# A change to a kernel

A Trainium2 kernel in raw Bass. Each change is traced through the code before it is run; then its result is given, and at the end why.

## The inputs

From the reference program:

~~~python
D_MODEL = 1024
BATCH = 1
SEQ = 1024
DEPTH = 1
DEC_BATCH = 1
DEC_SEQ = 64
PAST_LEN = 2048
CHUNK = 64
D_SSM = 512
SSM_GROUP = 16
N_GROUPS = D_SSM // SSM_GROUP
N_STATE = 64
N_HEADS = 8
N_KV_HEADS = 2
HEAD_DIM = 64
D_ATTN = N_HEADS * HEAD_DIM
KV_GROUP = N_HEADS // N_KV_HEADS
ROPE_DIM = HEAD_DIM // 4
ROPE_THETA = 500000.0
IDX_HEADS = 8
IDX_DIM = 64
TOPK_KEYS = 256
Q_BLOCK = 64
N_EXPERTS = 64
MOE_TOPK = 6
D_EXPERT = 256
D_SHARED = 256
ROUTED_SCALE = 2.5
MOE_BLOCK = 128
LN_EPS = 1e-5
ALPHA = (2 * DEPTH) ** 0.25
BETA = (8 * DEPTH) ** -0.25
IN_WIDTHS = (D_SSM, D_ATTN, N_KV_HEADS * HEAD_DIM, N_KV_HEADS * HEAD_DIM,
             IDX_HEADS * IDX_DIM, IDX_DIM, IDX_HEADS, 2 * D_MODEL)
IN_SPLITS = tuple(int(s) for s in np.cumsum(IN_WIDTHS)[:-1])
D_IN = sum(IN_WIDTHS)
kernel_name = "hybrid_s5_dsa_moe_stream_step"
~~~

The reference program's inputs, by name, type and shape:

~~~text
x_prompt: float32 [1, 1024, 1024]
x_sample: float32 [1, 64, 1024]
cache_k: float32 [1, 1, 2048, 2, 64]
cache_v: float32 [1, 1, 2048, 2, 64]
cache_idx_k: float32 [1, 1, 2048, 64]
state_ssm_re: float32 [1, 1, 32, 64]
state_ssm_im: float32 [1, 1, 32, 64]
w_in: float32 [1, 1024, 3912]
ssm_a_re: float32 [1, 32, 64]
ssm_a_im: float32 [1, 32, 64]
ssm_log_dt: float32 [1, 32]
ssm_b_re: float32 [1, 32, 64, 16]
ssm_b_im: float32 [1, 32, 64, 16]
ssm_c_re: float32 [1, 32, 16, 64]
ssm_c_im: float32 [1, 32, 16, 64]
ssm_d: float32 [1, 512]
w_glu: float32 [1, 512, 2048]
w_attn_proj: float32 [1, 512, 1024]
w_out: float32 [1, 1024, 1024]
ln1_g: float32 [1, 1024]
ln1_b: float32 [1, 1024]
w_router: float32 [1, 1024, 64]
router_bias: float32 [1, 64]
w_exp_gu: float32 [1, 64, 1024, 512]
w_exp_down: float32 [1, 64, 256, 1024]
w_sh_gu: float32 [1, 1024, 512]
w_sh_down: float32 [1, 256, 1024]
ln2_g: float32 [1, 1024]
ln2_b: float32 [1, 1024]
~~~

## The kernel

This version passes the check below. Parts that the changes do not touch are left out, as marked.

~~~python
from contextlib import ExitStack
import numpy as np
import concourse.bass as bass
from concourse import mybir
F32, I32, U32 = mybir.dt.float32, mybir.dt.int32, mybir.dt.uint32
ALU, ACT, AX = mybir.AluOpType, mybir.ActivationFunctionType, mybir.AxisListType
P = 128
DM = 1024
SEQ, DEC, PAST = 1024, 64, 2048
T = SEQ + DEC
NT = 9
DK = DM // P
# ... lines 13 to 20 left out
NE, MK, DE = 64, 6, 256
# ... lines 22 to 28 left out
NBP = NB_MAX + 2
# ... lines 30 to 45 left out
        self.fills, self.turn, self.at, self.counts, self.reader = [0] * 8, {}, {}, {}, [None] * 8
# ... lines 47 to 50 left out
        before = [self.reader[b] for b in range(first, first + n)]
        self.at[key] = (first, self.fills[first:first + n])
# ... lines 53 to 58 left out
def layer_program(nc, a, out):
    banks = Banks()
    with ExitStack() as ctx:
# ... lines 62 to 71 left out
        psum = ctx.enter_context(nc.psum_tensor("psum", [P, 8, 512], F32))
        arena = sb("arena", [P, 49792])
        def at(off, *shape):
            n = int(np.prod(shape))
            v = arena[:, off:off + n]
            if len(shape) == 1:
                return v
            names = "abcde"[:len(shape)]
            return v.rearrange(f"p ({' '.join(names)}) -> p {' '.join(names)}",
                               **{c: s for c, s in zip(names[1:], shape[1:])})
# ... lines 82 to 104 left out
        zi = at(44064, 2, 640)
        rel = at(45344, 4, 512)
        cikd = at(47392, 16, P)
        rtmp = at(49440, 4, 10, 8)
        y2 = at(32928, BL, DS)
        y2s = at(37024, BL, DS)
        yT = at(41120, 4, T)
        y64 = at(45472, DS)
        wgs = at(R, 2, 16, P)
        sg = at(R + 4096, 4, 384)
        w_q = at(34816, DK, 768)
        qT = at(41088, 4, T)
        zq = at(45440, 2, 768)
        kT = at(R, NKV, KEYS)
        v_tm = at(30400, 25, P)
        kdup = at(33600, 2, 256)
        ckd = at(46976, 4, 256)
        pr = [at(34816 + 2 * SEQ * j, 2, SEQ) for j in range(3)]
        pr_s = [at(8704, 2, PAST + DEC), at(34816, 2, PAST + DEC)]
        pT = at(33600, 2, 512)
        zeros = at(48512, 512)
        aT = at(45440, 4, T)
        wap = at(8704, 2, 12, P)
        sga = at(8704 + 3072, 4, 384)
        w_o = at(R, DK, DM)
        xre = at(47104, 2, DM)
        x1 = at(34816, NT, DM)
        ln1 = at(44032, 2, DM)
        w_sg = at(8704, DK, 2 * DE)
        w_sd = at(32320, 2, DM)
        w_r = at(12800, DK, NE)
        hsh = at(13312, 2, DE)
        hst = at(48000, 4, P)
        gcol = sb("gcol", [P, 2])
        sb64 = sb("sb64", [P, NE])
        gsum = sb("gsum", [P, 2])
        hshT = at(13824, 2, DE)
        rk = at(14336, NT, NE)
        cnt = at(14912, 4, NE)
        oh = at(49152, MK, NE)
        oh2 = at(34368, MK, NE)
        ewg = [at(15424, DK, 2 * DE), at(21568, DK, 2 * DE)]
        ewd = [at(15424 + 4096, 2, DM), at(21568 + 4096, 2, DM)]
# ... lines 148 to 155 stand in the diff
        ident = sb("ident", [P, P])
        tri = sb("tri", [P, P])
        ones = sb("ones", [P, P])
        iota64 = sb("iota64", [P, P])
        rope = sb("rope", [P, NT, 2, 8])
        pst = sb("pst", [P, P])
        ldt = sb("ldt", [P, 2])
        carry = sb("carry", [1, 1])
        par = sb("par", [P, 5, GP])
        sm = sb("sm", [P, 16, GP])
        pw = sb("pw", [P, 2, 9, GP])
        a8 = sb("a8", [P, 2, 2, GP])
        sct = sb("sct", [P, 2, 2, GP])
        dsk = sb("dsk", [GC, NG])
        iws = sb("iws", [P, NT, 8])
        best = sb("best", [P, 8])
        mx = sb("mx", [P, 2, 2, 8])
        mx1 = sb("mx1", [P, 2])
        nbias = sb("nbias", [P, 2, 2])
        rsum = sb("rsum", [P, 2, 2])
        rinv = sb("rinv", [P, 4, 2])
        stats = sb("stats", [P, 2, 6])
        mv = sb("mv", [P, 2])
        lst = sb("lst", [P, 4])
        rsc = sb("rsc", [P, 2, NE])
        rbias = sb("rbias", [P, NE])
        v8 = sb("v8", [P, 8])
        i8 = sb("i8", [P, 8], U32)
        idx = sb("idx", [P, NT, 8])
        gate = sb("gate", [P, NT, 8])
        sel = sb("sel", [P, 2, NE])
        cum = sb("cum", [P, NE])
        slot = sb("slot", [P, NT, 8])
        slot_i = sb("slot_i", [P, NT, 8], I32)
        sblk = sb("sblk", [P, NT, 8])
        sin_ = sb("sin_", [P, NT, 8])
        tokid = sb("tokid", [P, NT])
        tab = sb("tab", [P, 2, NBP])
        tid = [sb(f"tid{u}", [P, 1], I32) for u in range(2)]
        bexp = sb("bexp", [P, 4])
        bexp_i = sb("bexp_i", [P, 1], I32)
        brow = sb("brow", [1, P], I32)
        npair = sb("npair", [1, 8])
# ... lines 199 to 203 left out
        def s(name):
            if name not in S:
                S[name] = sem(name)
            return S[name]
# ... lines 208 to 257 left out
        def _(pe):
# ... lines 259 to 265 left out
            mm, tr = pe.matmul, pe.transpose
            pe.wait_ge(s("constants"), 8)
            for i in range(NT):
                r = rows(i)
                pe.wait_ge(s(x_part(i)), 16)
                for half in range(2):
                    b = claim(("x", i, half), "xT_ready")
                    for q in range(4):
                        k = 4 * half + q
                        last = tr(psum[:, b, q * P:q * P + r], xin[i][0:r, k::DK], ident[0:r, 0:r])
# ... lines 276 to 278 left out
            filled(tr(psum[:, b, 0:80], pst[0:80, :], ident[0:80, 0:80]), "par")
            pe.wait_ge(s("xT_ready"), 2 * NT)
            pe.wait_ge(s("w_u_loaded"), 16)
            for t in range(BL):
                if t == 4:
                    pe.wait_ge(s("c_loaded"), 16 * 32)
                    b = claim("c", "c_turned")
                    for n in range(4):
                        last = tr(psum[:, b, n * P:(n + 1) * P], cst[:, n // 2, n % 2, :], ident[:])
                    filled(last, "c")
                b = claim(("u", t), "u2_ready")
                for k in range(DK):
                    last = mm(psum[:, b, :], xT[:, k, t:SEQ:BL], w_u[:, k, :], start=k == 0, stop=k == DK - 1)
                filled(last, ("u", t))
            b = claim("u_s", "u64_ready")
            for k in range(DK):
                last = mm(psum[0:DEC, b, :], xT[:, k, SEQ:T], w_u[:, k, :], start=k == 0, stop=k == DK - 1)
            filled(last, "u_s")
            pe.wait_ge(s("u2_ready"), BL)
            for q4 in range(8):
                b = claim(("ut", q4), "uT_ready")
                for q in range(4):
                    g = 4 * q4 + q
                    last = tr(psum[:, b, q * P:(q + 1) * P], u2[:, g, :, :].rearrange("p t c -> p (t c)"), ident[:])
# ... lines 303 to 305 left out
            for g in range(NG):
                last = tr(psum[:, b, g * NJS:(g + 1) * NJS],
                          u2s[0:NJS, g, :, :].rearrange("p t c -> p (t c)"), ident[0:NJS, 0:NJS])
            filled(last, "uts")
            pe.wait_ge(s("s5_operators"), 2)
            for q4 in range(8):
                b = claim(("bt", q4), "bopT_ready")
                for q in range(4):
                    n = 4 * q4 + q
                    last = tr(psum[:, b, q * P:(q + 1) * P],
                              ba[:, n // GP, n % GP, :, :].rearrange("p t c -> p (t c)"), ident[:])
# ... lines 317 to 319 left out
            for gp in range(GP):
                b = claim(("b", gp), "b_ready")
                for part_ in range(2):
                    for e in range(2):
                        last = mm(psum[e * 64:(e + 1) * 64, b, part_ * UC:(part_ + 1) * UC],
# ... lines 325 to 328 left out
            for q4 in range(4):
                for e in range(2):
                    claim(("k", q4, e), "k_ready")
                for q in range(4):
                    for e in range(2):
                        b, _ = banks.at["k", q4, e]
                        for part_ in range(2):
                            last = mm(psum[0:GC, b, q * P:(q + 1) * P], bbar[e * 64:(e + 1) * 64, part_, 4 * q4 + q, :],
# ... lines 337 to 340 left out
            def z_index(i):
# ... lines 342 to 344 left out
                for key, c0, n in (("iq", 0, 512), ("ik", 512, 72)):
                    b = claim((key, i), "zi_ready", i + 1)
                    for k in range(DK):
                        last = mm(psum[0:r, b, 0:n], xT[:, k, tok(i)], w_i[:, k, c0:c0 + n],
                                  start=k == 0, stop=k == DK - 1)
                    filled(last, (key, i))
            def turn_index(i):
# ... lines 352 to 354 left out
                filled(tr(psum[:, b, 0:r], zi[0:r, i % 2, 512:640], ident[0:r, 0:r]), ("ikT", i))
                if i in CHOOSING:
                    b = claim(("iqT", i), "iqT_ready")
                    for q in range(4):
                        last = tr(psum[:, b, q * P:q * P + r], zi[0:r, i % 2, q * P:(q + 1) * P], ident[0:r, 0:r])
                    filled(last, ("iqT", i))
            def scores(i):
# ... lines 362 to 366 left out
                for _, c0, n in score_keys(i):
                    for h in range(NH):
                        b = claim(("s", i, c0, h), "rel_ready")
                        e = h % 2
                        filled(mm(psum[0:r, b, 0:n],
# ... lines 372 to 374 left out
            for i in range(NT):
# ... lines 376 to 380 left out
                if i == 7:
                    pe.wait_ge(s("cik_loaded"), 32)
                    for q4 in range(4):
                        b = claim(("cik", q4), "cik_ready")
                        for q in range(4):
                            last = tr(psum[:, b, q * P:(q + 1) * P], cikd[:, 4 * q4 + q, :], ident[:])
# ... lines 387 to 391 left out
            for sample in (1, 0):
                r, j0 = (NJS, NJ + 1) if sample else (NJ, 0)
                o = lambda gp, e: psum[0:r, banks.at["y", sample, gp // 4, e][0], gp % 4 * P:(gp % 4 + 1) * P]
                for gp in range(GP):
                    for e in range(2):
                        if gp % 4 == 0:
                            claim(("y", sample, gp // 4, e), "y2s_ready" if sample else "y_ready")
                        mm(o(gp, e), uT[:, 2 * gp + e, j0:j0 + r], m_op[:, 2 * gp + e, :], start=gp % 4 == 0,
                           stop=False)
                pe.wait_ge(s("state_ready"), 2 - sample)
                for gp in range(GP):
                    for part_ in range(2):
                        for e in range(2):
                            last = mm(o(gp, e), hp[e * 64:(e + 1) * 64, j0:j0 + r, part_, gp],
# ... lines 406 to 411 left out
            for q in range(4):
                last = tr(psum[0:GP, b, q * P:(q + 1) * P], hp[:, (NJ, HC - 1)[q // 2], q % 2, :], ident[:])
            filled(last, "hst")
            for t in range(BL):
                b = claim(("yt", t), "yT_ready")
                for q in range(4):
                    last = tr(psum[:, b, q * P:(q + 1) * P], y2[:, t, q * P:(q + 1) * P], ident[:])
# ... lines 419 to 421 left out
            for q in range(4):
                last = tr(psum[:, b, q * DEC:(q + 1) * DEC], y64[0:DEC, q * P:(q + 1) * P], ident[0:DEC, 0:DEC])
            filled(last, "yts")
            for d in range(DK):
                pe.wait_ge(s(f"wgs_loaded{d % 2}"), 48 * (d // 2 + 1))
                for c, (t0, n) in enumerate(TOK_CHUNKS):
                    for key, w0, src, nk in (("gs", 0, xT, DK), ("glu", 12, yT, 4), ("val", 8, yT, 4)):
# ... lines 429 to 431 left out
                        for k in range(nk):
                            last = mm(psum[:, b, 0:n], wgs[:, d % 2, w0 + k, :], src[:, k, t0:t0 + n],
                                      start=k == 0, stop=k == nk - 1)
                        filled(last, (key, d, c))
            def z_qkv(i):
# ... lines 437 to 439 left out
                for key, c0, n in (("q", 0, 512), ("kv", 512, 256)):
                    b = claim((key, i), "zq_ready", i + 1)
                    for k in range(DK):
                        last = mm(psum[0:r, b, 0:n], xT[:, k, tok(i)], w_q[:, k, c0:c0 + n],
                                  start=k == 0, stop=k == DK - 1)
                    filled(last, (key, i))
            def turn_qkv(i):
# ... lines 447 to 449 left out
                for q in range(4):
                    last = tr(psum[:, b, q * P:q * P + r], zq[0:r, i % 2, q * P:(q + 1) * P], ident[0:r, 0:r])
                filled(last, ("qT", i))
                b = claim(("kT", i), "qT_ready")
                for q in range(2):
                    last = tr(psum[:, b, q * P:q * P + r], kdup[0:r, i % 2, q * P:(q + 1) * P], ident[0:r, 0:r])
                filled(last, ("kT", i))
            def turn_cached(j):
                pe.wait_ge(s(f"ck_loaded{j % 4}"), 32 * (j // 4 + 1))
                b = claim(("ck", j), "ckT_ready")
                for q in range(2):
                    last = tr(psum[:, b, q * P:(q + 1) * P], ckd[:, j % 4, q * P:(q + 1) * P], ident[:])
# ... lines 462 to 470 left out
            def logits(n):
# ... lines 472 to 477 left out
                for c0, m in split(keys(i)[1], 512):
                    for e in range(2):
                        b = claim(("l", n, c0, e), "masked", pool=LOGITS)
                        k0 = keys(i)[0] + c0
                        filled(mm(psum[0:r, b, 0:m], qT[e * 64:(e + 1) * 64, hp_, tok(i)],
                                  kT[e * 64:(e + 1) * 64, hp_ // 2, k0:k0 + m], start=True, stop=True),
                               ("l", n, c0, e))
            def turn_probs(n, q):
# ... lines 486 to 491 left out
                for c in range(gn):
                    k0, w = key_tiles(i)[g0 + c]
                    for e in range(2):
                        last = tr(psum[0:w, b, (2 * c + e) * P:(2 * c + e) * P + r], probs_at(n)[0:r, e, k0:k0 + w],
                                  ident[0:r, 0:r])
                filled(last, ("p", n, q))
            def values(n, q):
# ... lines 499 to 507 left out
                for c in range(gn):
                    k0, w = key_tiles(i)[g0 + c]
                    v0 = k0 // P + (8 if i == NT - 1 else 0)
                    for e in range(2):
                        o = psum[e * 64:(e + 1) * 64, b, (n % 2) * P:(n % 2) * P + r]
                        last = mm(o, v_tm[0:w, v0, (hp_ // 2) * HD:(hp_ // 2 + 1) * HD],
# ... lines 514 to 516 left out
            def sums(n):
                r, b = rows(ATT[n][0]), banks.at[("o", n // 2)][0]
                pe.wait_ge(s("rinv_ready"), n + 1)
                for e in range(2):
                    last = mm(psum[e * 64:(e + 1) * 64, b, (2 + n % 2) * P:(2 + n % 2) * P + r],
                              rinv[0:r, n % 4, e:e + 1].broadcast_to([r, HD]), ident[0:r, 0:r],
# ... lines 523 to 542 left out
            def gate_attention(steps):
                for d, c in steps:
# ... lines 545 to 547 left out
                    for key, w0, src, nk in (("ga", 0, xT, DK), ("ao", 8, aT, 4)):
# ... lines 549 to 551 left out
                        for k in range(nk):
                            last = mm(psum[:, b, 0:n], wap[:, w % 2, w0 + k, :], src[:, k, t0:t0 + n],
# ... lines 554 to 560 left out
            def project(i):
                r = rows(i)
                claim(("wo", i), "res_ready", n=2, pool=SIX)
                for j in range(2):
                    for k in range(DK):
                        last = mm(psum[0:r, banks.at[("wo", i)][0] + j, :], g1[:, k, tok(i)],
                                  w_o[:, k, j * 512:(j + 1) * 512], start=k == 0, stop=k == DK - 1)
                    filled(last, ("wo", i), j)
            def turn_x1(i):
                r = rows(i)
                pe.wait_ge(s("x1_ready"), i + 1)
                for half in range(2):
                    b = claim(("x1", i, half), "x1T_ready", pool=SIX)
                    for q in range(4):
                        last = tr(psum[:, b, q * P:q * P + r], x1[0:r, i, 4 * half + q::DK], ident[0:r, 0:r])
                    filled(last, ("x1", i, half))
            def project_x1(i, key, w, n, reader):
                r = rows(i)
                b = claim((key, i), reader, pool=SIX)
                for k in range(DK):
                    last = mm(psum[0:r, b, 0:n], x1T[:, k, tok(i)], w[:, k, :], start=k == 0, stop=k == DK - 1)
                filled(last, (key, i))
            def rank(i):
# ... lines 584 to 586 left out
                if i > 0:
                    pe.wait_ge(s("cum_ready"), i)
                    mm(psum[0:r, b, 0:NE], ones[:, 0:r], cum[:], start=True, stop=False)
                filled(mm(psum[0:r, b, 0:NE], tri[0:r, 0:r], sel[0:r, i % 2, :], start=i == 0, stop=True), ("rk", i))
            def turn_hidden(i):
# ... lines 592 to 594 left out
                for k in range(2):
                    last = tr(psum[:, b, k * P:k * P + r], hsh[0:r, i % 2, k::2], ident[0:r, 0:r])
                filled(last, ("ht", i))
            def shared_down(i):
# ... lines 599 to 601 left out
                for j in range(2):
                    for k in range(2):
                        last = mm(psum[0:r, banks.at[("sd", i)][0] + j, :], hshT[:, i % 2, k * P:k * P + r],
# ... lines 605 to 608 left out
            def shared_up(i):
                b = claim(("sg", i), "hsh_ready", pool=(6 + i,) if i < 2 else SIX)
                for k in range(DK):
                    last = mm(psum[0:rows(i), b, 0:2 * DE], x1T[:, k, tok(i)], w_sg[:, k, :],
# ... lines 613 to 615 left out
                if i < NT:
                    project(i)
                else:
                    shared_up(i - NT)
                if 0 <= i - 1 < NT:
                    turn_x1(i - 1)
                if 0 <= i - 2 < NT:
                    rank(i - 2)
                if 0 <= i - 1 < NT:
                    pe.wait_ge(s("x1T_ready"), 2 * i)
                    if i == 1:
                        pe.wait_ge(s("w_s_loaded"), 64)
                    project_x1(i - 1, "r", w_r, NE, "rsc_ready")
            for i in range(NT + 1):
                if 2 <= i < NT:
                    shared_up(i)
                if i == 0:
                    pe.wait_ge(s("cum_ready"), NT)
                    b = claim("cnt", "blocks_planned", 1, pool=SIX)
                    filled(mm(psum[:, b, 0:NE], ones[:], cum[:], start=True, stop=True), "cnt")
                else:
                    turn_hidden(i - 1)
                    for m in planned_in(i - 1):
                        if m == 0:
                            claim("tab", "tab_ready", pool=(6,))
                        r, o = rows(m // MK), onehot[:, m % 12, :]
                        pe.wait_ge(s("onehot_ready"), m + 1)
                        pe.wait_ge(s("token_ready"), m + 1)
                        last = mm(psum[:, banks.at["tab"][0], 0:2 * NBP], o[0:r, 0:P], o[0:r, P:P + 2 * NBP],
                                  start=m == 0, stop=m == NT * MK - 1)
                        if m < NT * MK - 1:
                            last.then_inc(s("onehot_used"), 1)
                        else:
                            filled(last, "tab")
                    shared_down(i - 1)
            pe.wait_ge(s("blocks_planned"), 2)
            last_pair = pe.value_load(npair_i[0:1, 1:2], min_val=NE // 2 - 1, max_val=NBP // 2 - 1)
            def turn_rows(u, loads):
                pe.wait_ge(s(f"xg_loaded{u}"), loads)
                for half in range(2):
                    for q in range(4):
                        last = tr(psum[:, half, q * P:(q + 1) * P], xg[u][:, 4 * half + q::DK], ident[:])
                    last.then_inc(s(f"xg_turned{half}"), 1)
# ... lines 659 to 695 stand in the diff
            def ld(dst, src, name, small=False):
                sp.dma_start(dst, src, allow_slow_non_contiguous=small).then_inc(s(name), 16)
            def load_x(a0, a1):
                if a0 == NT - 1:
                    ld(xin[a0][0:DEC, :], a["x_sample"][0], x_part(a0))
                else:
                    ld(at(32928 + a0 * DM, a1 - a0, DM),
                       a["x_prompt"][0, a0 * P:a1 * P, :].rearrange("(t p) f -> p t f", p=P), x_part(a0))
            w_in = a["w_in"][0]
            w_glu = a["w_glu"][0]
            by_chunk = lambda w: w.rearrange("(p k) f -> p k f", k=DK)
            load_x(*X_PARTS[0])
            load_x(*X_PARTS[1])
            flat = lambda ap: ap.rearrange("(q e) n -> q (e n)", e=2)
            for q, name in enumerate(("ssm_a_re", "ssm_a_im")):
                ld(pst[q * GP:(q + 1) * GP, :], flat(a[name][0]), "params_loaded")
            for q, name in enumerate(("state_ssm_re", "state_ssm_im")):
                ld(pst[(q + 2) * GP:(q + 3) * GP, :], flat(a[name][0, 0]), "params_loaded")
            ld(ldt[64:80, :], a["ssm_log_dt"][0].rearrange("(q e) -> q e", e=2), "params_loaded")
            for part_ in X_PARTS[2:]:
                load_x(*part_)
            ld(w_u, by_chunk(w_in[:, 0:DS]), "w_u_loaded")
            for q, name in enumerate(("ssm_b_re", "ssm_b_im")):
                ld(braw[:, q, :, :], a[name][0].rearrange("(q e) n c -> (e n) q c", e=2), "b_loaded")
            for q, name in enumerate(("ssm_c_re", "ssm_c_im")):
                for half in range(2):
                    for g8 in range(8):
                        g = 16 * half + 2 * g8
                        ld(cst[g8 * GC:(g8 + 1) * GC, q, half, :].rearrange("c (e n) -> c e n", e=2),
                           a[name][0, g:g + 2].rearrange("e c n -> c e n"), "c_loaded")
            ld(dsk[:], a["ssm_d"][0].rearrange("(g c) -> c g", c=GC), "d_loaded", small=True)
            ld(rope[:], a["rope_table"].rearrange("(t p) a f -> p t a f", p=P), "rope_loaded")
            sp.wait_ge(s("u64_ready"), 1)
            for t in range(BL):
                ld(u2s[0:NJS, :, t, :], u64[t:DEC:BL, :].rearrange("p (g c) -> p g c", c=GC), "u2s_ready")
            sp.wait_ge(s("uT_ready"), 9)
            ld(w_i, by_chunk(w_in[:, 1280:1864]), "w_i_loaded")
            sp.wait_ge(s("s5_operators"), 4)
            ld(kpad_d.rearrange("g c (l o) -> c g l o", o=GC), kpad, "kpad_stored")
            sp.wait_ge(s("kpad_stored"), 16)
            for t in range(BL):
                ld(m_op[t * GC:(t + 1) * GC, :, :],
                   kpad_d.rearrange("g c l -> c g l")[:, :, (7 - t) * GC:(7 - t) * GC + P], "m_loaded")
# ... lines 739 to 793 left out
                    await_bank(sp, ("ao", d0, 2 if before == "late" else 1))
                ld(wap[:, w % 2, 0:8, :], by_chunk(w_in[:, 2888 + d * P:2888 + (d + 1) * P]), f"wap_loaded{w % 2}")
                ld(wap[:, w % 2, 8:12, :], w_ap[:, d * P:(d + 1) * P].rearrange("(k p) f -> p k f", p=P),
                   f"wap_loaded{w % 2}")
            sp.wait_ge(s("masked"), 2 * sum(len(split(keys(ATT[n][0])[1], 512)) for n in PROMPT))
            for w in range(DK):
                load_wap(w)
            name, value = moved[len(ATT) - 2, len(key_groups(NT - 1)) - 1]
            sp.wait_ge(s(name), value)
            load_wap(DK)
            load_wap(DK + 1)
            sp.wait_ge(s("aT_ready"), len(ATT) // 2)
            ld(w_o, a["w_out"][0].rearrange("(k p) f -> p k f", p=P), "w_o_loaded")
            sp.wait_ge(s("v_stored"), 16 * NT)
            ld(w_sd, a["w_sh_down"][0].rearrange("(p k) f -> p k f", k=2), "w_s_loaded")
            for w in range(DK + 2, 2 * DK):
                load_wap(w)
            def load_xre(i):
                if i >= 2:
                    sp.wait_ge(s("normed"), i - 1)
                src = a["x_prompt"][0, tok(i), :] if i < NT - 1 else a["x_sample"][0]
                ld(xre[0:rows(i), i % 2, :], src, f"xre_loaded{i % 2}")
            sp.wait_ge(s("mixed_ready"), 3 * DK)
            load_xre(0)
            load_xre(1)
            for q, name in enumerate(("ln1_g", "ln1_b")):
                ld(ln1[:, q, :], a[name].broadcast_to([P, DM]), "ln1_loaded")
            ld(w_sg, by_chunk(a["w_sh_gu"][0]), "w_s_loaded")
            ld(w_r, by_chunk(a["w_router"][0]), "w_s_loaded")
            ld(rbias[:], a["router_bias"].broadcast_to([P, NE]), "w_s_loaded")
            for i in range(NT):
                if i >= 2:
                    load_xre(i)
                sp.wait_ge(s("x1_ready"), i + 1)
                ld(x1_d[tok(i), :], x1[0:rows(i), i, :], "x1_stored")
            sp.wait_ge(s("blocks_planned"), 3)
            ld(blk_d, bexp_i[:], "blk_stored")
            sp.wait_ge(s("blk_stored"), 16)
            ld(brow[:], blk_d.rearrange("p a -> a p"), "blk_stored")
            sp.wait_ge(s("blk_stored"), 32)
            sp.wait_ge(s("blocks_planned"), 2)
            last_pair = sp.value_load(npair_i[0:1, 1:2], min_val=NE // 2 - 1, max_val=NBP // 2 - 1)
            def expert(n):
                return sp.value_load(brow[0:1, bass.ds(n, 1)], min_val=0, max_val=NE - 1)
# ... lines 838 to 844 stand in the diff
                load_gu(e, u)
                load_dn(e, u)
            sp.wait_ge(s("egu_full"), 1)
            load_gu(expert(2), 0)
            with sp.Fori(0, last_pair) as ip:
                for u in range(2):
                    n = ip * 2 + u
                    e, after = expert(n + 2), expert(n + 3)
                    sp.wait_ge(s("egu_full"), n + 2)
                    load_gu(after, 1 - u)
                    sp.wait_ge(s("edn_full1"), n + 1)
                    load_dn(e, u)
            for q, name in enumerate(("ln2_g", "ln2_b")):
                ld(ln2[:, q, :], a[name].broadcast_to([P, DM]), "ln2_loaded")
            sp.wait_ge(s("ewg_loaded0"), last_pair * 16 + 32)
            for u in range(2):
                sp.wait_ge(s(f"y_stored{u}"), last_pair * 16 + 32)
            sp.nop().then_inc(s("slots_done"), 1)
            for i in range(NT):
                sp.wait_ge(s("out_ready"), i + 1)
                ld(out["y_p"][0, tok(i), :] if i < NT - 1 else out["y_s"][0], x1[0:rows(i), i, :], "out_stored")
            sp.wait_ge(s("out_stored"), 16 * NT)
            sp.wait_ge(s("v_stored"), 16 * NT)
            sp.wait_ge(s("k_stored0"), 16 * 5)
            sp.wait_ge(s("k_stored1"), 16 * 4)
            sp.wait_ge(s("ik_stored0"), 16 * 5)
            sp.wait_ge(s("ik_stored1"), 16 * 4)
            sp.wait_ge(s("h_stored"), 64)
        @block.gpsimd
        def _(pool):
            steps = [0]
            def step(ins):
                steps[0] += 1
                ins.then_inc(pool_step, 1)
                pool.wait_ge(pool_step, steps[0])
            tt = pool.tensor_tensor
            step(pool.memset(ident[:], 0.0))
            pool.affine_select(out=ident[:], in_=ident[:], compare_op=ALU.not_equal, fill=1.0, base=0,
                               pattern=[[-1, P]], channel_multiplier=1).then_inc(s("constants"), 1)
            step(pool.memset(tri[:], 0.0))
            pool.affine_select(out=tri[:], in_=tri[:], compare_op=ALU.is_ge, fill=1.0, base=0,
                               pattern=[[-1, P]], channel_multiplier=1).then_inc(s("constants"), 1)
            pool.memset(ones[:], 1.0).then_inc(s("constants"), 1)
            pool.iota(iota64[:], [[1, P]], base=0, channel_multiplier=0,
# ... lines 889 to 969 left out
            def gather(u):
                pool.indirect_dma_start(xg[u], None, x1_d,
                                        bass.IndirectOffsetOnAxis(ap=tid[u][:, 0:1], axis=0)
# ... lines 973 to 980 left out
            last_pair = pool.value_load(npair_i[0:1, 1:2], min_val=NE // 2 - 1, max_val=NBP // 2 - 1)
            with pool.Fori(0, last_pair) as ip:
                for u in range(2):
                    n = ip * 2 + u
# ... lines 985 to 990 left out
            for i in range(NT + 1):
                for k in range(MK if i < NT else 0):
# ... lines 993 to 995 left out
                    pool.indirect_dma_start(part[0:rows(i), m % 8, :], None, slots_d,
                                            bass.IndirectOffsetOnAxis(ap=slot_i[0:rows(i), i, k:k + 1], axis=0)
# ... lines 998 to 1004 left out
        def _(act):
            def f(dst, src, fn=ACT.Copy, **kw):
                return act.activation(dst, src, fn, **kw)
# ... lines 1008 to 1019 left out
            f(sm[:, 5, :], sm[:, 2, :], ACT.Sin, scale=0.5).then_inc(s("trig_ready"), 1)
# ... lines 1021 to 1041 left out
            def take_zi(i):
# ... lines 1043 to 1052 left out
                f(iws[0:r, i, :], bank(("ik", i))[0:r, 64:72], scale=8 ** -0.5).then_inc(s("zi_ready"), 1)
# ... lines 1054 to 1059 left out
            def take_scores(i):
                r = rows(i)
                for _, c0, n in score_keys(i):
                    for h in range(NH):
# ... lines 1064 to 1066 left out
                        take(("s", i, c0, h), rel[0:r, m % 4, 0:n], bank(("s", i, c0, h))[0:r, 0:n], "rel_ready",
                             ACT.Relu, scale=HD ** -0.5)
# ... lines 1069 to 1133 left out
            def soften(n, e):
# ... lines 1135 to 1138 left out
                f(p, p, ACT.Exp, bias=nbias[0:r, n % 2, e:e + 1], scale=HD ** -0.5,
# ... lines 1140 to 1153 left out
                    if m >= 4:
                        act.wait_ge(s("mixed_ready"), m - 3)
                    take(("ga", d, c), sga[:, m % 4, 0:n], bank(("ga", d, c))[:, 0:n], "sga_ready", ACT.Sigmoid)
            attend(PROMPT)
            gate_attention(EARLY)
            attend(SAMPLE)
            gate_attention(LATE)
            def norm(i):
                r = rows(i)
                act.wait_ge(s("var_ready"), i + 1)
                f(lst[0:r, 1:2], lst[0:r, 0:1], ACT.Sqrt).then_inc(s("std_ready"), 1)
                act.wait_ge(s("rstd_ready"), i + 1)
                f(x1[0:r, i, :], xre[0:r, i % 2, :], ACT.Identity, bias=lst[0:r, 3:4],
                  scale=lst[0:r, 2:3]).then_inc(s("normed"), 1)
            def after_norm(i):
                r = rows(i)
                if i >= 2:
                    act.wait_ge(s("sel_ready"), i - 1)
                take(("r", i), rsc[0:r, i % 2, :], bank(("r", i))[0:r, 0:NE], "rsc_ready", ACT.Sigmoid)
            for i in range(NT + 2):
                if 0 <= i - 1 < NT:
                    for half in range(2):
                        key = ("x1", i - 1, half)
                        take(key, x1T[:, 4 * half:4 * half + 4, tok(i - 1)], quad(key, rows(i - 1)), "x1T_ready")
                if i < NT:
                    norm(i)
                if 0 <= i - 1 < NT:
                    after_norm(i - 1)
            for i in range(NT + 1):
                if i < NT:
                    await_bank(act, ("sg", i))
                    if i >= 2:
                        await_bank(act, ("ht", i - 2))
                    f(hsh[0:rows(i), i % 2, :], bank(("sg", i))[0:rows(i), 0:DE], ACT.Silu
                      ).then_inc(s("silu_ready"), 1)
                if i > 0:
                    r = rows(i - 1)
                    take(("ht", i - 1), hshT[:, (i - 1) % 2, :].rearrange("p (k n) -> p k n", k=2)[:, :, 0:r],
                         quad(("ht", i - 1), r)[:, 0:2, :], "hshT_ready")
            act.wait_ge(s("blocks_planned"), 2)
            last_pair = act.value_load(npair_i[0:1, 1:2], min_val=NE // 2 - 1, max_val=NBP // 2 - 1)
            def half_rows(u, blocks):
                act.wait_ge(s("xg_turned0"), blocks)
# ... lines 1197 to 1206 stand in the diff
                f(yb[u][:, 0:512], psum[:, 4 + 2 * u, :], ACT.Copy,
                  scale=gcol[:, u:u + 1]).then_inc(s("y_half"), 1)
            def store_y(u, n):
                act.wait_ge(s("y_half"), (n + 1) * 2)
                act.dma_start(slots_d[bass.ds(n * P, P), :], yb[u]).then_inc(s(f"y_stored{u}"), 16)
            act.wait_ge(s("tab_ready"), 1)
            for u in range(2):
                act.dma_start(slots_d[(NBP - 1) * P:NBP * P, u * P:(u + 1) * P], ident[:]
                              ).then_inc(s(f"y_stored{u}"), 16)
# ... lines 1216 to 1233 stand in the diff
            for i in range(NT):
                r = rows(i)
                act.wait_ge(s("var_ready"), NT + i + 1)
                f(lst[0:r, 1:2], lst[0:r, 0:1], ACT.Sqrt).then_inc(s("std_ready"), 1)
                act.wait_ge(s("rstd_ready"), NT + i + 1)
                f(x1[0:r, i, :], x1[0:r, i, :], ACT.Identity, bias=lst[0:r, 3:4],
                  scale=lst[0:r, 2:3]).then_inc(s("normed"), 1)
        @block.vector
        def _(dve):
            steps = [0]
            def step(ins):
                steps[0] += 1
                ins.then_inc(dve_step, 1)
                dve.wait_ge(dve_step, steps[0])
            tt, ts, stt = dve.tensor_tensor, dve.tensor_scalar, dve.scalar_tensor_tensor
            dve.wait_ge(s("params_loaded"), 16 * 5)
            dve.tensor_copy(pst[64:80, :].rearrange("q (e n) -> q e n", e=2),
                            ldt[64:80, :].unsqueeze(2).broadcast_to([GP, 2, NS])).then_inc(s("param_rows"), 1)
            ar, ai = par[:, 0, :], par[:, 1, :]
            dve.wait_ge(s("par_ready"), 1)
            dve.wait_ge(s("trig_ready"), 1)
            tt(sm[:, 1, :], sm[:, 0, :], ar, ALU.mult)
            step(tt(sm[:, 6, :], sm[:, 0, :], ai, ALU.mult))
            step(ts(sm[:, 7, :], sm[:, 6, :], 1.0 / TWO_PI, ROUND, ALU.mult, ALU.add))
            step(ts(sm[:, 7, :], sm[:, 7, :], ROUND, None, ALU.subtract))
            step(stt(sm[:, 8, :], sm[:, 7, :], -6.28125, sm[:, 6, :], ALU.mult, ALU.add))
            step(stt(sm[:, 8, :], sm[:, 7, :], -0.0019350051879882812, sm[:, 8, :], ALU.mult, ALU.add))
            step(stt(sm[:, 8, :], sm[:, 7, :], -(TWO_PI - 6.28125 - 0.0019350051879882812), sm[:, 8, :],
                     ALU.mult, ALU.add))
            ts(sm[:, 2, :], sm[:, 8, :], 3.1415925, -3.1415925, ALU.min, ALU.max).then_inc(s("angle_ready"), 1)
            tt(sm[:, 9, :], ar, ar, ALU.mult)
            step(tt(sm[:, 10, :], ai, ai, ALU.mult))
            step(tt(sm[:, 9, :], sm[:, 9, :], sm[:, 10, :], ALU.add))
            step(dve.reciprocal(sm[:, 10, :], sm[:, 9, :]))
            dve.memset(pw[:, 0, 0, :], 1.0)
            dve.memset(pw[:, 1, 0, :], 0.0)
            dve.wait_ge(s("trig_ready"), 2)
            step(tt(sm[:, 11, :], sm[:, 5, :], sm[:, 5, :], ALU.mult))
            step(ts(sm[:, 11, :], sm[:, 11, :], -2.0, 1.0, ALU.mult, ALU.add))
            tt(pw[:, 0, 1, :], sm[:, 3, :], sm[:, 11, :], ALU.mult)
            step(tt(pw[:, 1, 1, :], sm[:, 3, :], sm[:, 4, :], ALU.mult))
            step(ts(sm[:, 12, :], pw[:, 0, 1, :], -1.0, None, ALU.add))
            tt(sm[:, 13, :], sm[:, 12, :], ar, ALU.mult)
            tt(sm[:, 14, :], pw[:, 1, 1, :], ai, ALU.mult)
            tt(sm[:, 15, :], pw[:, 1, 1, :], ar, ALU.mult)
            step(tt(sm[:, 6, :], sm[:, 12, :], ai, ALU.mult))
# ... lines 1280 to 1334 left out
            step(tt(skip, ident[0:GC, 0:GC].unsqueeze(1).broadcast_to([GC, NG, GC]),
# ... lines 1336 to 1397 left out
            def mask(n):
# ... lines 1399 to 1402 left out
                for q, (c0, w) in enumerate(chunks):
                    for e in range(2):
                        key = ("l", n, c0, e)
                        await_bank(dve, key)
                        dve.tensor_tensor_reduce(out=p[0:r, e, c0:c0 + w], in0=bank(key)[0:r, 0:w],
                                                 in1=mk[0:r, MASK_AT[i] + c0:MASK_AT[i] + c0 + w], scale=1.0,
# ... lines 1409 to 1516 left out
            def gate_shared(i):
# ... lines 1518 to 1521 left out
                tt(h, h, bank(("sg", i))[0:r, DE:2 * DE], ALU.mult).then_inc(s("hsh_ready"), 1)
# ... lines 1523 to 1564 left out
                step(tt(rk[0:r, i, :], rk[0:r, i, :], base_[0:r, :], ALU.add))
                expert_match(i)
                step(tt(oh2[0:r], oh[0:r], rk[0:r, i, :].unsqueeze(1).broadcast_to([r, MK, NE]), ALU.mult))
                step(dve.reduce_sum(slot[0:r, i, 0:MK], oh2[0:r], AX.X))
            def block_and_place():
                dve.tensor_copy(slot_i[:], slot[:])
                step(ts(sblk[:], slot[:], -63.5, 1.0 / P, ALU.add, ALU.mult))
                step(ts(sblk[:], sblk[:], ROUND, None, ALU.add))
                step(ts(sblk[:], sblk[:], -ROUND, None, ALU.add))
                stt(sin_[:], sblk[:], -float(P), slot[:], ALU.mult, ALU.add).then_inc(s("slots_ready"), 1)
                dve.wait_ge(s("slots_ready"), 1)
            def list_rows(u, column):
                ts(tid[u][:], column, 1.0, None, ALU.mult).then_inc(s("tid_ready"), 1)
            dve.wait_ge(s("x1_stored"), 16 * NT)
            for i in range(NT + 1):
                if i < NT:
                    gate_shared(i)
                if i == NT - 1:
                    await_bank(dve, "tab")
                    dve.tensor_copy(tab[:].rearrange("p a b -> p (a b)"), bank("tab")[:, 0:2 * NBP]
                                    ).then_inc(s("tab_ready"), 1)
                    dve.wait_ge(s("tab_ready"), 1)
                    list_rows(0, tab[:, 0, 0:1])
                    list_rows(1, tab[:, 0, 1:2])
                if i > 0:
                    add_shared(i - 1)
                if i < 3:
                    for j in range(3 * i, 3 * i + 3):
                        slots(j)
                if i == 2:
                    block_and_place()
                for m in planned_in(i):
                    r, k = rows(m // MK), m % MK
                    if m >= 12:
                        dve.wait_ge(s("onehot_used"), m - 11)
                    o = onehot[0:r, m % 12, :]
                    ts(o[:, 0:P], iota64[0:r, :], sin_[0:r, m // MK, k:k + 1], None, ALU.is_equal)
                    ts(o[:, P + NBP:], iota64[0:r, 0:NBP], sblk[0:r, m // MK, k:k + 1],
                       gate[0:r, m // MK, k:k + 1], ALU.is_equal, ALU.mult).then_inc(s("onehot_ready"), 1)
            dve.wait_ge(s("base_ready"), NT)
            last_pair = dve.value_load(npair_i[0:1, 1:2], min_val=NE // 2 - 1, max_val=NBP // 2 - 1)
            def half_rows(u, blocks):
                dve.wait_ge(s("xg_turned1"), blocks)
                dve.tensor_copy(xgT[u][:, 4:8, :], psum[:, 1, :].rearrange("p (q n) -> p q n", q=4)
# ... lines 1609 to 1615 stand in the diff
                dve.wait_ge(s("gcol_ready"), blocks)
                dve.wait_ge(s("edn_full1"), blocks)
                ts(yb[u][:, 512:1024], psum[:, 5 + 2 * u, :], gcol[:, u:u + 1], None,
                   ALU.mult).then_inc(s("y_half"), 1)
            half_rows(0, 1)
            list_rows(0, tab[:, 0, 2:3])
            gate_up(0, 1)
            half_rows(1, 2)
            with dve.Fori(0, last_pair) as ip:
                for u in range(2):
                    n = ip * 2 + u
                    list_rows(1 - u, tab[:, 0, bass.ds(n + 3, 1)])
                    gate_up(1 - u, n + 2)
                    half_rows(u, n + 3)
                    half_y(u, n, n + 1, ip * 16 + 16)
            gate_up(1, last_pair * 2 + 2)
            half_y(0, last_pair * 2, last_pair * 2 + 1, last_pair * 16 + 16)
            half_y(1, last_pair * 2 + 1, last_pair * 2 + 2, last_pair * 16 + 16)
            for i in range(NT):
                r = rows(i)
                x = x1[0:r, i, :]
                for k in range(MK):
                    m = i * MK + k
                    dve.wait_ge(s(f"part_loaded{m % 8}"), 16 * (m // 8 + 1))
                    tt(x, x, part[0:r, m % 8, :], ALU.add).then_inc(s("part_used"), 1)
                    dve.wait_ge(s("part_used"), m + 1)
                statistics(x, r, NT + i)
_INS = ["x_prompt", "x_sample", "cache_k", "cache_v", "cache_idx_k", "state_ssm_re", "state_ssm_im",
        "w_in", "ssm_a_re", "ssm_a_im", "ssm_log_dt", "ssm_b_re", "ssm_b_im", "ssm_c_re", "ssm_c_im", "ssm_d",
        "w_glu", "w_attn_proj", "w_out", "ln1_g", "ln1_b", "w_router", "router_bias",
        "w_exp_gu", "w_exp_down", "w_sh_gu", "w_sh_down", "ln2_g", "ln2_b"]
_OUTS = [("y_p", (1, SEQ, DM)), ("y_s", (1, DEC, DM)),
         ("k_p", (1, 1, SEQ, NKV, HD)), ("v_p", (1, 1, SEQ, NKV, HD)), ("ik_p", (1, 1, SEQ, HD)),
         ("hre_p", (1, 1, NG, NS)), ("him_p", (1, 1, NG, NS)),
         ("k_s", (1, 1, DEC, NKV, HD)), ("v_s", (1, 1, DEC, NKV, HD)), ("ik_s", (1, 1, DEC, HD)),
         ("hre_s", (1, 1, NG, NS)), ("him_s", (1, 1, NG, NS))]
def rope_table():
    pos = np.zeros(NT * P, np.float32)
    pos[:SEQ] = np.arange(SEQ)
    pos[SEQ:T] = PAST + np.arange(DEC)
    inv = np.float32(500000.0) ** (-np.arange(8, dtype=np.float32) * np.float32(2.0) / np.float32(16.0))
    ang = (pos[:, None] * inv.astype(np.float32)).astype(np.float32)
    return np.stack([np.cos(ang), np.sin(ang)], axis=1).astype(np.float32)
def kernel(**inputs):
    import concourse.bacc as _bacc
    from concourse.bass_utils import run_bass_kernel_spmd as _run
    nc = _bacc.Bacc("TRN2", target_bir_lowering=False, num_devices=1)
    arrays, a, out = {}, {}, {}
    for name in _INS:
        x = np.ascontiguousarray(inputs[name])
# ... lines 1666 to 1674 left out
~~~

## The check

Each version is built for the chip and then run in the instruction-level simulator with its race detector on. The run must end, and the outputs must be finite and agree with the reference within bounds. A version can fail by a data race, a semaphore race, a deadlock, NaN or inf, wrong values, a read of memory that it has not written, or a refusal by the build. The simulator fills memory that was never written with NaN and refuses most reads of bytes that still belong to an earlier tile. The race detector takes semaphore waits and drains, with what follows from them, as order. Queue order serves between TensorE's matmuls and transposes, except in the row-tile case below; on another engine it does not order a compute instruction's write after an earlier compute instruction's read, whatever the distance. It also counts as data races, when nothing orders them, two engines on one PSUM bank and 32-partition quadrant, reads included; two matmuls from different row tiles of one tiling mode into one bank and quadrant; and two Pool instructions in which different Q7 cores both read or both write the same 16 partitions, the cores being counted from each operand's start partition. A wait on an engine's compute instruction covers its earlier compute instructions. Most reads of SBUF or PSUM bytes last written under another tensor's name are refused, padding included.

## Change 1, to the kernel above

~~~diff
--- before.py
+++ after.py
@@ -148,8 +148,8 @@
         xg = [at(0, DM), at(1024, DM)]
         xgT = [at(2048, DK, P), at(3072, DK, P)]
         yb = [at(4096, DM), at(5120, DM)]
-        eh = at(6144, 4, DE)
-        ehT = [at(7168, 2, P), at(7424, 2, P)]
+        eh = at(6144, 2, DE)
+        ehT = [at(7168, 2 * P), at(7424, 2 * P)]
         onehot = at(27712, 12, P + 2 * NBP)
         part = at(15424, 8, DM)
         ln2 = at(10752, 2, DM)
@@ -659,37 +659,31 @@
             def gate_and_up(u, blocks, loads):
                 pe.wait_ge(s("xgT_ready"), blocks * 2)
                 pe.wait_ge(s(f"ewg_loaded{u}"), loads)
-                for k in range(DK):
-                    last = mm(psum[:, 2, :], xgT[u][:, k, :], ewg[u][:, k, :], start=k == 0, stop=k == DK - 1)
+                for f in range(4):
+                    for k in range(DK):
+                        last = mm(psum[:, 2 + u, f * P:(f + 1) * P], ewg[u][:, k, f * P:(f + 1) * P], xgT[u][:, k, :],
+                                  start=k == 0, stop=k == DK - 1)
                 last.then_inc(s("egu_full"), 1)
-            def turn_eh(u, blocks):
+            def down(u, blocks, loads):
                 pe.wait_ge(s("eh_ready"), blocks)
-                for k in range(2):
-                    last = tr(psum[:, 3, k * P:(k + 1) * P], eh[:, 2 + u, k::2], ident[:])
-                last.then_inc(s("eh_turned"), 1)
-            def down(u, blocks, loads):
-                pe.wait_ge(s("ehT_ready"), blocks)
                 pe.wait_ge(s(f"ewd_loaded{u}"), loads)
                 for j in range(2):
                     for k in range(2):
-                        last = mm(psum[:, 4 + 2 * u + j, :], ehT[u][:, k, :], ewd[u][:, k, j * 512:(j + 1) * 512],
+                        last = mm(psum[:, 4 + 2 * u + j, :], ehT[u][:, k * P:(k + 1) * P], ewd[u][:, k, j * 512:(j + 1) * 512],
                                   start=k == 0, stop=k == 1)
                     last.then_inc(s(f"edn_full{j}"), 1)
             pe.wait_ge(s("base_ready"), NT)
             turn_rows(0, 16)
             gate_and_up(0, 1, 16)
             turn_rows(1, 16)
-            turn_eh(0, 1)
             with pe.Fori(0, last_pair) as ip:
                 for u in range(2):
                     n = ip * 2 + u
                     gate_and_up(1 - u, n + 2, ip * 16 + 16 + 16 * u)
                     turn_rows(u, ip * 16 + 32)
                     down(u, n + 1, ip * 16 + 16)
-                    turn_eh(1 - u, n + 2)
             gate_and_up(1, last_pair * 2 + 2, last_pair * 16 + 16)
             down(0, last_pair * 2 + 1, last_pair * 16 + 16)
-            turn_eh(1, last_pair * 2 + 2)
             down(1, last_pair * 2 + 2, last_pair * 16 + 16)
         @block.sync
         def _(sp):
@@ -838,7 +832,7 @@
             def load_gu(e, u):
                 ld(ewg[u], a["w_exp_gu"][0, bass.ds(e, 1)].rearrange("a (p k) f -> (a p) k f", k=DK), f"ewg_loaded{u}")
             def load_dn(e, u):
-                ld(ewd[u], a["w_exp_down"][0, bass.ds(e, 1)].rearrange("a (p k) f -> (a p) k f", k=2),
+                ld(ewd[u], a["w_exp_down"][0, bass.ds(e, 1)].rearrange("a (k p) f -> (a p) k f", k=2),
                    f"ewd_loaded{u}")
             for u in range(2):
                 e = expert(u)
@@ -1197,10 +1191,7 @@
                 f(xgT[u][:, 0:4, :], psum[:, 0, :].rearrange("p (q n) -> p q n", q=4)).then_inc(s("xgT_ready"), 1)
             def silu(u, blocks):
                 act.wait_ge(s("egu_full"), blocks)
-                f(eh[:, u, :], psum[:, 2, 0:DE], ACT.Silu).then_inc(s("esilu_ready"), 1)
-            def take_eh(u, blocks):
-                act.wait_ge(s("eh_turned"), blocks)
-                f(ehT[u], psum[:, 3, 0:2 * P].rearrange("p (k n) -> p k n", k=2)).then_inc(s("ehT_ready"), 1)
+                f(eh[:, u, :], psum[:, 2 + u, 0:DE], ACT.Silu).then_inc(s("esilu_ready"), 1)
             def half_y(u, blocks):
                 act.wait_ge(s("gcol_ready"), blocks)
                 act.wait_ge(s("edn_full0"), blocks)
@@ -1216,18 +1207,15 @@
             half_rows(0, 1)
             silu(0, 1)
             half_rows(1, 2)
-            take_eh(0, 1)
             with act.Fori(0, last_pair) as ip:
                 for u in range(2):
                     n = ip * 2 + u
                     silu(1 - u, n + 2)
                     half_rows(u, n + 3)
                     half_y(u, n + 1)
-                    take_eh(1 - u, n + 2)
                     store_y(u, n)
             silu(1, last_pair * 2 + 2)
             half_y(0, last_pair * 2 + 1)
-            take_eh(1, last_pair * 2 + 2)
             store_y(0, last_pair * 2)
             half_y(1, last_pair * 2 + 2)
             store_y(1, last_pair * 2 + 1)
@@ -1609,7 +1597,7 @@
                                 ).then_inc(s("xgT_ready"), 1)
             def gate_up(u, blocks):
                 dve.wait_ge(s("esilu_ready"), blocks)
-                tt(eh[:, 2 + u, :], eh[:, u, :], psum[:, 2, DE:2 * DE], ALU.mult).then_inc(s("eh_ready"), 1)
+                tt(ehT[u], eh[:, u, :], psum[:, 2 + u, DE:2 * DE], ALU.mult).then_inc(s("eh_ready"), 1)
             def half_y(u, n, blocks, stores):
                 dve.wait_ge(s(f"y_stored{u}"), stores)
                 ts(gcol[:, u:u + 1], tab[:, 1, bass.ds(n, 1)], 1.0, None, ALU.mult).then_inc(s("gcol_ready"), 1)
~~~

### Trace

1. The diff, hunk by hunk.
- Views: `eh` shrinks to `at(6144, 2, DE)`. `ehT` becomes two flat 256-column views at 7168 and 7424.
- PE: `gate_and_up` uses `ewg` as stationary and `xgT` as moving operand, in four column groups of bank `2 + u`. `turn_eh` goes. `down` waits on `eh_ready` instead of `ehT_ready`.
- PE schedule: three `turn_eh` calls go.
- SP: `ewd` is loaded as `(k p)` instead of `(p k)`.
- ACT: `silu` reads bank `2 + u`. `take_eh` and its three calls go, and with them `eh_turned` and `ehT_ready`.
- DVE: `gate_up` writes `ehT[u]` from `eh[:, u, :]` and bank `2 + u`.

2. Values. For chunk f, `ewg[u][:, k, f*P:(f+1)*P]` is [128, 128] and `xgT[u][:, k, :]` is [128, 128]. The output is hidden unit f*128 + p on partitions by token on columns. Chunks 0 and 1 are the gate (columns 0:256), chunks 2 and 3 the up half (256:512). The product at column k*128 + t is hidden unit k*128 + p of token t. `down` takes `ehT[u][:, k*P:(k+1)*P]` against `ewd[u][:, k, :]`, which under `(k p)` is row k*128 + p. The contraction matches. Gate columns and k strides of `xgT` and `ewg` still agree on `(p k)`.

3. Accumulation. Does `start` of chunk 1 spoil chunk 0 in the same bank? The Trainium skill's PSUM page says that a first matmul clears the bits of the bank, not the data. Chunk 0's eight matmuls are finished in program order before chunk 1 begins, so its sums stay.

4. Legality. Each output is 128 fp32 columns in one bank. The DVE product has one PSUM and one SBUF input and an SBUF output, all [128, 256]. `"a (k p) f -> (a p) k f"` merges a dimension of size 1 with p; the step of p is one row of 1024. The size-1 dimension adds no address, but the builder's treatment of it is not printed.

5. Number blocks b = 0, 1, 2, ..., with L = `last_pair`. PE order: turn 0, gate 0, turn 1; then in trip n: gate n+1, turn n+2, down n; then gate 2L+1, down 2L, down 2L+1. Can gate b overwrite bank `2 + b%2` too early? Its former readers are silu b-2 and gate_up b-2. Down b-2 waits `eh_ready` >= b-1 before gate b, and that increment follows the silu through `esilu_ready`. For b = 2: down 0 in trip 0, gate 2 in trip 1. For the last, gate 2L+1 follows down 2L-1. Closed. The first writes of banks 2 and 3 both follow PE's `base_ready` wait; some earlier waits are left out.

6. Can DVE overwrite `ehT[u]` while down b-2 reads it? gate_up n+1 in trip n follows half_y n-1, which waited `edn_full1` >= n, so down n-1 is done. The epilogue's gate_up 2L+1 follows half_y 2L-1 with `edn_full1` >= 2L. Closed. For `eh[:, u, :]`, silu n+1 waits `egu_full` >= n+2, from gate n+1, which follows down n-1 and so gate_up n-1. Closed.

7. Can down n overwrite banks 4+2u and 5+2u before half_y n-2 has read them? Formerly take_eh n guarded this. Now down n waits gate_up n. On DVE that follows half_y n-2. It also waits silu n, which ACT issues in trip n-1 after its own half_y n-2 in trip n-2. A wait on a compute instruction covers earlier compute instructions of its engine, so both readers are ordered.

8. Weight reloads: `load_gu` into `ewg[1-u]` waits `egu_full` >= n+2, attached to the last of the 32 matmuls. `load_dn` still waits `edn_full1`. Turns of banks 0 and 1 follow the `xgT_ready` wait of the preceding gate. No wait in the printed lines names the removed semaphores; the Pool loop's lines are left out.

9. Progress. Gate 1 needs `xgT_ready` 4, from half_rows 1 on ACT (after silu 0) and on DVE (after gate_up 0). These need only gate 0 and turn 1. Down 0 needs gate_up 0. No cycle appears.

10. `y_half` has two incrementers, ACT's half_y and DVE's half_y, and `store_y` waits `(n + 1) * 2`. Does take_eh's removal let DVE run a block ahead of ACT? Within the loop, DVE half_y n+1 follows gate_up n+2, which waits `esilu_ready` >= n+3. ACT issues that silu in trip n+1, after the wait in `store_y(u, n)` of trip n. So in trip 0 block 1's DVE increment cannot help meet the wait for 2. At the last trip, half_y 2L is held the same way by silu 2L+1. The loop closes.

11. Epilogue. ACT: silu 2L+1, half_y 2L, store 2L, half_y 2L+1, store 2L+1. DVE: gate_up 2L+1, half_y 2L, half_y 2L+1, with no gate_up between the last two. Formerly ACT's `take_eh(1, last_pair * 2 + 2)` stood after half_y 2L, and down 2L+1 waited on it. Now down 2L+1 waits only `eh_ready` >= 2L+2 and its weights, both independent of ACT's half_y 2L.

12. What else holds DVE's half_y 2L+1? `y_stored1` >= 16L + 16 is the initial store plus blocks 1 to 2L-1. `gcol_ready` is DVE's own. `edn_full1` >= 2L+2 comes from down 2L+1. None needs ACT's half_y 2L.

13. With numbers: after the loop `y_half` stands at 4L. ACT's `store_y(0, last_pair * 2)` waits 4L+2. The intended increments are ACT half_y 2L and DVE half_y 2L. DVE half_y 2L and DVE half_y 2L+1 can also make 4L+2 while ACT's write of `yb[0][:, 0:512]` is in flight. Does ACT's queue order save it? The store is a DMA, and the Trainium skill's overview has engines synchronize only through semaphores; its DVE page shows that order on one engine alone is no completion fence. The DMA may then read the old half of `yb[0]`. The wait can be met by different increments, and the late DVE increment is not ordered after it. The data race on `yb[0]` is the consequence.

14. Forecast: values, banks, loop reuse and progress hold. The fault is the epilogue wait on `y_half`, present because the removed take_eh 2L+1 was what held down 2L+1, and so DVE's last increment, behind ACT's half_y 2L. It should be reported as a semaphore race, with a data race on `yb[0]` as the nearest alternative and a refusal of the new rearrange as a lesser one.

Verdict before the run: it fails with a semaphore race (chance of passing: 10 in 100).

### Result

The version failed with a semaphore race.

~~~text
SemaphoreRace: DVE (I-11673) increments semaphore 249:y_half from 135 to 136 and is not ordered after Activation (I-11985)'s wait for it >= 134, which can be met by Activation (I-8582) (incremented it to 133) and also by this update: on hardware the wait may pass after either.
~~~

## Trying a fix

Step 13 found this fault. With `last_pair` 33, Activation's wait for 134 is `store_y(0, last_pair * 2)`; Activation's 133 is its half_y for block 66, and DVE's 135 to 136 is block 67's. That DVE increment needs ordering after both block 66 halves.

~~~diff
--- before.py
+++ after.py
@@ -1619,4 +1619,5 @@
             gate_up(1, last_pair * 2 + 2)
             half_y(0, last_pair * 2, last_pair * 2 + 1, last_pair * 16 + 16)
+            dve.wait_ge(s("y_half"), last_pair * 4 + 2)
             half_y(1, last_pair * 2 + 1, last_pair * 2 + 2, last_pair * 16 + 16)
             for i in range(NT):
~~~

DVE's last increment now follows both increments that the wait for 134 counts. Activation's next increment follows its own wait for 134, so it cannot stand in at DVE's new wait. No cycle arises: Activation's block 66 half needs only `gcol_ready` and `edn_full0`, already supplied. No space or semaphore is added. The main remaining risk is a value or final-phase fault, since the run stopped near the end of the expert blocks. Chance of passing: 90 in 100.

The patched version passed the check.

The run confirms that DVE's added wait closes the race; the patched version was not run on a chip. It cures the fault and keeps the change whole. It gives up the overlap of DVE's last half with ACT's half of the block before. The same wait on PE before the last `down` would also serve (not run). Of the forecast's "needs only `gcol_ready` and `edn_full0`": ACT's half also stands behind `silu(1, last_pair * 2 + 2)`, whose `egu_full` does not depend on the new wait.

## Why change 1 failed

Where every increment of the semaphore is 1, as on `y_half`, an increment that a `wait_ge` did not count must be ordered after the wait or after the increments it counted. The message reports that DVE's last increment is not ordered after the wait and can help meet it. Before the change, `take_eh(1, last_pair * 2 + 2)` stood behind ACT's `half_y(0, ...)`, and the last `down` waited for its `ehT_ready`. A chip can be harmed: the PSUM page says the sequencer waits for dispatch, not completion, so the store can read `yb[0][:, 0:512]` too early (not run).

The trace in hindsight. The forecast was right, by the real cause. Step 13 decided it, on step 11's finding that the removed `take_eh` had held back the last `down`; both hold.

The patched version adds one wait on `y_half` and leaves the rest of the change as it was. Its pass settles step 4's doubt about the builder and the new rearrange, and supports steps 2, 5 to 7, 9 and 10. Step 13's second hazard, the race on `yb[0]`, is absent there, since DVE's last increment comes only after both halves of block 2L. Steps 5 and 8 leave the early waits and the Pool loop to lines left out.

To carry over. When a change removes a stage between engines, list which later increments that stage held back, and recheck in the epilogue as well as the loop every wait on a semaphore that more than one engine increments.
